# A change to a kernel

A Trainium2 kernel in raw Bass. Each change is traced through the code before it is run; then its result is given, and at the end why.

## The inputs

From the reference program:

~~~python
D_MODEL = 2048
BATCH = 1
SEQ = 256
DEPTH = 2
HEAD_DIM = 128
N_HEADS = D_MODEL // HEAD_DIM
BLOCK = 128
GRID_W = 64
ROW_WIN = 8
COL_WIN = 16
A_HEADS = N_HEADS // 2
B_HEADS = N_HEADS // 2
DIFF_QK_DIM = HEAD_DIM // 2
LAMBDA_INIT = 0.2
C_HEADS = N_HEADS // 2
C_PATTERNS = ((128, 1), (512, 4), (2048, 16))
C_GROUPS = len(C_PATTERNS)
D_HEADS = N_HEADS // 2
D_KV_HEADS = D_HEADS // 4
D_HALF_WINDOW = 128
ROPE_THETA = 500000.0
ROPE_FRACTION = 4
RMS_EPS = 1e-6
NEG_INF = -1e30
EVEN_IN_WIDTHS = (
    A_HEADS * HEAD_DIM, A_HEADS * HEAD_DIM, A_HEADS * HEAD_DIM, A_HEADS * HEAD_DIM,
    B_HEADS * 2 * DIFF_QK_DIM, B_HEADS * 2 * DIFF_QK_DIM, B_HEADS * HEAD_DIM, B_HEADS * HEAD_DIM,
)
EVEN_OUT = A_HEADS * HEAD_DIM + B_HEADS * HEAD_DIM
ODD_OUT = C_HEADS * HEAD_DIM + D_HEADS * HEAD_DIM
kernel_name = "hybrid_natten_diff_dilated_swa_encoder"
_drawn_inputs = setup_inputs
def setup_inputs(seed: int = 0) -> dict:
    key = jax.random.key(seed)
    ks = jax.random.split(key, 16)
    d = D_MODEL
    def nrm(k, shape, scale):
        return jax.random.normal(k, shape, jnp.float32) * scale
    even_in = sum(EVEN_IN_WIDTHS)
    odd_in = sum(ODD_IN_WIDTHS)
    return {
        "x": nrm(ks[0], (BATCH, SEQ, D_MODEL), 1.0),
        "l0_pre_g": 1.0 + nrm(ks[1], (d,), 0.05),
        "l0_w_in": nrm(ks[2], (d, even_in), d ** -0.5),
        "l0_rpb": nrm(ks[3], (A_HEADS, 2 * ROW_WIN - 1, 2 * COL_WIN - 1), 0.5),
        "l0_lam_q1": nrm(ks[4], (DIFF_QK_DIM,), 0.1),
        "l0_lam_k1": nrm(ks[5], (DIFF_QK_DIM,), 0.1),
        "l0_lam_q2": nrm(ks[6], (DIFF_QK_DIM,), 0.1),
        "l0_lam_k2": nrm(ks[7], (DIFF_QK_DIM,), 0.1),
        "l0_subln_g": 1.0 + nrm(ks[8], (HEAD_DIM,), 0.05),
        "l0_w_out": nrm(ks[9], (EVEN_OUT, d), EVEN_OUT ** -0.5),
        "l0_post_g": 1.0 + nrm(ks[10], (d,), 0.05),
        "l1_pre_g": 1.0 + nrm(ks[11], (d,), 0.05),
        "l1_w_in": nrm(ks[12], (d, odd_in), d ** -0.5),
        "l1_sink": nrm(ks[13], (D_HEADS,), 1.0),
        "l1_w_out": nrm(ks[14], (ODD_OUT, d), ODD_OUT ** -0.5),
        "l1_post_g": 1.0 + nrm(ks[15], (d,), 0.05),
    }
def setup_inputs(seed=0):
    import zlib
    import numpy as np
    out = dict(_drawn_inputs(seed))
    spreads = {}
    factors = {'l1_sink': 8.0}
    for name, (base, spread) in spreads.items():
        noise = np.random.default_rng([zlib.crc32(name.encode()), seed]).standard_normal(out[name].shape)
        drawn = base * np.exp(spread * noise) if base else spread * noise
        out[name] = jnp.asarray(drawn.astype(out[name].dtype))
    for name, factor in factors.items():
        out[name] = (out[name] * factor).astype(out[name].dtype)
    return out
~~~

## The kernel

This version passes the check below. Parts that the changes do not touch are left out, as marked.

~~~python
from contextlib import ExitStack
import numpy as np
import concourse.bass as bass
from concourse import mybir
ALU = mybir.AluOpType
ACT = mybir.ActivationFunctionType
AX_X = mybir.AxisListType.X
F32 = mybir.dt.float32
F32R = mybir.dt.float32r
P = 128
SEQ = 256
D_MODEL = 2048
NT = SEQ // P
KT = D_MODEL // P
NB = 512
CK = 4
CHUNKS = KT // CK
HEAD = 128
UH = NB // HEAD
# ... lines 20 to 25 stand in the diff
QK_DMAS = 16 * QUADS * QUADS
NEG = -1.0e30
EPS = 1e-6
OUT_BLOCKS = D_MODEL // NB
GRID_W = 64
ROWS = SEQ // GRID_W
RPB_R, RPB_C = 15, 31
# ... lines 33 to 36 left out
CREDITED = ("o_full", "o_taken", "probs_turned", "pt_ready", "probs_ready", "unit_done", "o_squared", "roped")
BODIES = (5, 8)
LAYER_CHUNKS = [n * BODY + CHUNKS + OUT_BLOCKS * CHUNKS for n in BODIES]
CHUNK0 = (0, LAYER_CHUNKS[0])
# ... lines 41 to 61 left out
class Unit:
    def __init__(self, kind, layer, body, index, step=0, mask=None):
        self.kind, self.layer, self.mask = kind, layer, mask
# ... lines 65 to 75 left out
    def at(self, j):
# ... lines 77 to 80 left out
        return [j for j in range(self.heads) if h - self.at(j) in offsets]
ATTENTION = [
    ("A", 0, 1, 0, 1, None), ("A", 0, 2, 1, 1, None), ("B", 0, 3, 2, 1, None), ("B", 0, 4, 3, 1, None),
# ... lines 84 to 90 stand in the diff
        def sem(name):
            return ctx.enter_context(nc.semaphore(name))
        credit = sb("credit", [P, len(CREDITED)])
        raw = sb("raw", [P, RAW, CK * NB])
        w_hi = sb("w_hi", [P, SPLIT, CK * NB], F32R)
        w_lo = sb("w_lo", [P, SPLIT, CK * NB], F32R)
        act_hi = sb("act_hi", [P, KT, SEQ], F32R)
        act_lo = sb("act_lo", [P, KT, SEQ], F32R)
        unit = sb("unit", [P, 3, NT, NB])
# ... lines 100 to 102 left out
        resid = sb("resid", [P, NT, D_MODEL])
# ... lines 104 to 113 left out
        scores = sb("scores", [P, 2, NT * SEQ])
        probs = sb("probs", [P, 2, NT * SEQ])
        pT = sb("pT", [P, 2 * SEQ])
# ... lines 117 to 122 left out
        unit_out = sb("unit_out", [P, NT, NB])
# ... lines 124 to 127 left out
        postg = sb("postg", [P, D_MODEL])
        preg = sb("preg", [P, 2, KT])
# ... lines 130 to 132 left out
        lame = sb("lame", [P, 2])
        neglam = sb("neglam", [P, 1])
        subg = sb("subg", [P, HEAD])
# ... lines 136 to 141 stand in the diff
        warm = sb("warm", [P, 1])
        std = sb("std", [P, NT])
        pre_r = sb("pre_r", [P, NT])
        post_r = sb("post_r", [P, NT])
# ... lines 146 to 157 left out
        wexp = sb("wexp", [P, 2, 8])
        wsum = sb("wsum", [P, 8])
        row_sum = sb("row_sum", [P, 32])
# ... lines 161 to 168 stand in the diff
        probs_flat = probs[:, :, :].rearrange("p a n -> p (a n)")
        unit_out_flat = unit_out[:, :, :].rearrange("p t n -> p (t n)")
        blocks = postg[:, :].rearrange("p (j b n) -> p j b n", j=QUADS, b=2)
        acc = [[ctx.enter_context(nc.psum_tensor(f"acc{s}_{t}", [P, NB], F32)) for t in range(NT)]
               for s in range(3)]
# ... lines 174 to 180 stand in the diff
                 "probs_turned p_out p_in pt_ready o_full o_squared o_taken unit_done "
                 "m_new m_diff m_exp m_wsum m_scaled "
                 "pre_sq pre_sum pre_var pre_std pre_rdy lam_p lam_s lam_e bias_rdy "
# ... lines 184 to 190 stand in the diff
        def const(name):
            a, n = CONST_COLS[name]
            return cst[:, a:a + n]
# ... lines 194 to 207 left out
        def raw_quads(blk, rows=slice(0, P)):
            return qk_raw[rows, :, blk, :].rearrange("p a (n c) -> p a n c", c=QUAD)
        def turned_next(layer, u):
# ... lines 211 to 216 stand in the diff
        @block.sync
# ... lines 218 to 227 stand in the diff
                load_x(2 * c + 1)
            def load(at, i=0):
                if at >= ALL_CHUNKS:
                    return
                sp.wait_ge(S["lo_ready"], at + BODY * i - RAW + 1)
                if isinstance(i, int):
                    src = weights[at + BODY * i]
                else:
                    src = weights[bass.ds(sp.snap(i * BODY + at), 1)].rearrange("a p n -> p (a n)")
                sp.dma_start(raw[:, at % RAW, :], src).then_inc(landed[at % RAW], 16)
            def gather(index):
                sp.wait_ge(S["qk_turned"], index + 1)
                for a in range(QUADS):
                    for j in range(QUADS):
                        sp.dma_start(qk_raw[j * QUAD:(j + 1) * QUAD, a, :, :], blocks[a * QUAD:(a + 1) * QUAD, j, :, :]).then_inc(
                            S["qk_in"], 16)
            def move_probs(u, j):
                n = (NT if u.kind == "G" else NT * NT) * QUAD
                sp.wait_ge(S["probs_turned"], u.head(j) + 1)
                sp.dma_start(p_moved[j, :, :, :, 0:n].rearrange("j a k n -> (a k) j n"),
                             p_blocks[:, 0:QUADS * n].rearrange("p (j n) -> p j n", j=QUADS)).then_inc(S["p_out"], 16)
                sp.wait_ge(S["p_out"], 16 * u.plain(j) + 16)
# ... lines 250 to 267 left out
            for t in range(NT):
                for n in range(OUT_BLOCKS):
                    cols = slice(n * NB, (n + 1) * NB)
                    sp.wait_ge(x_new[t], OUT_BLOCKS + n + 1)
                    sp.dma_start(out[t * P:(t + 1) * P, cols], resid[:, t, cols]).then_inc(S["out_sent"], 16)
            sp.wait_ge(S["out_sent"], 16 * NT * OUT_BLOCKS)
        @block.gpsimd
# ... lines 275 to 281 stand in the diff
            pool.dma_start(subg[:, :], subln.partition_broadcast(P)).then_inc(S["vecs_in"], 16)
            pool.dma_start(sinkb[:, :], sink.partition_broadcast(P)).then_inc(S["vecs_in"], 16)
            for h in range(8):
                for t in range(NT):
                    for half in range(2):
                        r = 2 * t + half
                        src = bass.AP(rpb.tensor, h * RPB_R * RPB_C + (7 - r) * RPB_C + 15 - (GRID_W - 1),
                                      [[1, GRID_W], [RPB_C, ROWS], [1, GRID_W]])
                        at = (h * NT + t) * SEQ
                        pool.dma_start(bias_in[half * 64:half * 64 + 64, at:at + SEQ].rearrange(
                            "p (j k) -> p j k", j=ROWS), src).then_inc(bias_in_two[h // 2], 16)
            def rotate(u, k, blk, cols, group):
# ... lines 294 to 304 left out
                count = 2 * (u.index - 2) + k
                pool.tensor_tensor(rc, v[whole], cos.to_broadcast(shape), ALU.mult).then_inc(S["rope_a"], 1)
                pool.tensor_tensor(rs[first], v[second], sin[first].to_broadcast(shape[:3] + [h]),
                                   ALU.mult).then_inc(S["rope_a"], 1)
                pool.tensor_tensor(rs[second], v[first], sin[second].to_broadcast(shape[:3] + [h]),
                                   ALU.mult).then_inc(S["rope_a"], 1)
                pool.wait_ge(S["rope_a"], 3 * count + 3)
                pool.tensor_tensor(v[whole], rc, rs, ALU.add).then_inc(S["roped"], 1)
            pool.wait_ge(S["consts_in"], 16)
            for layer in range(2):
                for u, _, _ in loops(pool, layer):
                    if u is None or u.kind == "A":
                        continue
                    turns = ((0, NB), (1, NB), (2, 2 * HEAD)) if u.kind == "D" else ((0, NB), (1, NB))
# ... lines 319 to 326 left out
                if layer == 0:
                    pool.wait_ge(S["qk_in"], QK_DMAS * UNITS[0])
                    pool.dma_start(postg[:, :], post_g[0].partition_broadcast(P)).then_inc(S["postg_in"], 16)
                    pool.wait_ge(S["map1_full"], 2 * UH)
                    for t in range(NT):
                        pool.dma_start(resid[:, t, :], x_perm[t * P:(t + 1) * P, :]).then_inc(S["resid_in"], 16)
            pool.wait_ge(S["masked"], UH * 10)
            pool.dma_start(postg[:, :], post_g[1].partition_broadcast(P)).then_inc(S["postg_in"], 16)
        @block.tensor
        def _(pe):
            def products(g, buf, places, tiles, first, done=None, lower=None):
                if places[0] == (0, 0):
                    pe.wait_ge(S["lo_ready"], g + 1)
                terms = [(kk, t, act_hi, w) for kk, t in places for w in (w_hi, w_lo)]
                terms += [(kk, t, act_lo, w_hi) for kk, t in places]
                for n, (kk, t, a, w) in enumerate(terms):
                    if lower is not None and n == 2 * len(places):
                        pe.wait_ge(S["turn_taken"], lower)
                    kt = first + kk
# ... lines 346 to 350 left out
            def half_chunk(g, buf, half, tiles, first, lower=None):
                products(g, buf, [(kk, t) for kk in (2 * half, 2 * half + 1) for t in range(NT)], tiles, first,
                         S["chunk_used"] if half == 1 else None, lower)
            def tile_chunk(g, buf, t, tiles, first, lower=None, first_done=None):
# ... lines 355 to 371 stand in the diff
                for n, src in enumerate(srcs):
                    m = nc.tensor.transpose(bank[f % 2][:, n * P:(n + 1) * P], src, ident[:, :])
# ... lines 374 to 384 left out
            def turn_shared_k(u):
                pe.wait_ge(S["roped"], CREDIT + 2 * (u.index - 2) + 3)
# ... lines 387 to 390 left out
            def score(u, j):
# ... lines 392 to 400 left out
                for t in range(NT):
                    mine = t * UH + j % UH
                    if u.kind == "G":
                        cols = slice(t * P, (t + 1) * P)
# ... lines 405 to 433 left out
            def turn_probs(u, j):
# ... lines 435 to 438 left out
                for t in range(NT):
                    for k in range(NT):
                        w, at = SEQ, (t * NT + k) * P
                        m = nc.tensor.transpose(X[:, at:at + P], p[:, t * w + k * P:t * w + (k + 1) * P], ident[:, :])
                m.then_inc(S["probs_turned"], 1)
            def weigh(u, j):
                pe.wait_ge(S["pt_ready"], u.head(j) + 1)
                if j == 0:
                    pe.wait_ge(S["proj_ready"], PROJ0[u.layer] + 3 * u.body)
# ... lines 448 to 457 left out
            def attention(u, h):
# ... lines 459 to 470 left out
                    for j in u.stages(h, 1):
                        score_map(u, j, 1)
# ... lines 473 to 478 stand in the diff
                for u, b, i in loops(pe, layer):
                    for h in range(2 * BODY):
                        s, half = divmod(h, 2)
                        blk, c = divmod(s, CHUNKS)
# ... lines 483 to 490 stand in the diff
                            elif layer == 1:
                                pe.wait_ge(S["y_scaled"], (3, 4, 2)[blk])
                        if layer == 0 and u is None and s == 0:
                            first_products(half)
                        elif layer == 0 and u is None and s < CHUNKS:
                            half_chunk(s, s % SPLIT, half, acc[0], c * CK, lower=h + 1)
                        elif u is None and s < CHUNKS:
# ... lines 498 to 504 left out
                for s in range(CHUNKS + len(OUT_ORDER) - 2):
                    n, c = (-1, s) if s < CHUNKS else OUT_ORDER[s - CHUNKS]
                    tiles = acc[0 if n < 0 else OUT_SET[n]]
                    for half in range(2):
# ... lines 509 to 513 left out
                            turn_mix(layer, k, 1)
                        if half == 0 and c == 0:
                            if n < 3:
                                pe.wait_ge(S["proj_ready"], PROJ0[layer] + 3 * B + n - 1)
                            else:
                                pe.wait_ge(S["y_scaled"], OUT_BLOCKS * layer + 1)
                        if half == 0 and s >= CHUNKS:
                            pe.wait_ge(S["turn_taken"], 16 * layer + 8 + 2 * (c + 1))
                        half_chunk(g0 + s, (g0 + s) % SPLIT, half, tiles, c * CK)
                for t in range(NT):
                    for s in range(CHUNKS + len(OUT_ORDER) - 2, CHUNKS + len(OUT_ORDER)):
# ... lines 525 to 527 left out
                        tile_chunk(g0 + s, (g0 + s) % SPLIT, t, acc[OUT_SET[n]], c * CK,
                                   first_done=S["tile_done"] if c == CHUNKS - 1 else None)
        @block.scalar
        def _(act):
# ... lines 532 to 544 stand in the diff
                    act.wait_ge(S["chunk_used"], at + BODY * i - SPLIT + 1)
                nc.scalar.activation(w_hi[:, at % SPLIT, :], raw[:, at % RAW, :], ACT.Copy).then_inc(S["hi_ready"], 1)
            def take(chunks, blk, dst):
                act.wait_ge(S["chunk_used"], chunks)
                for t in range(NT):
                    m = nc.scalar.activation(dst[:, t, :], acc[blk][t][:, :], ACT.Copy, scale=pre_r[:, t:t + 1])
                m.then_inc(S["proj_ready"], 1)
            def exps(u, j):
# ... lines 553 to 564 left out
                if u.kind == "D":
                    nc.scalar.activation(sinke[:, 2 * j:2 * j + 2], negm[:, 2 * j:2 * j + 2], ACT.Exp,
                                         bias=sinkb[:, j:j + 1]).then_inc(S["sink_ready"], 1)
# ... lines 568 to 575 left out
            def split_qk_hi(u):
                act.wait_ge(S["qk_in"], QK_DMAS * u.index + QK_DMAS)
                if u.kind == "B":
                    act.wait_ge(S["q_zeroed"], 1)
                    for c in range(2):
                        rows = slice(64 * c, 64 * c + 64)
# ... lines 582 to 630 left out
            def turned(f, layer):
                if f < 8:
                    act.wait_ge(x_in[f], 16)
                    for kt in (2 * f, 2 * f + 1):
                        m = nc.scalar.activation(act_hi[:, kt, :], xT[:, kt, :], ACT.Copy, scale=preg[:, 0, kt:kt + 1])
                    m.then_inc(S["turn_hi"], 1)
                    return
                act.wait_ge(S["turn_full"], f + 1 - 8)
                if 16 <= f < 24:
                    c, t = START[f - 16]
                    for kk in range(CK):
                        kt = c * CK + kk
                        m = nc.scalar.activation(act_hi[:, kt, t * P:(t + 1) * P], bank[f % 2][:, kk * P:(kk + 1) * P],
                                                 ACT.Copy, scale=preg[:, 1, kt:kt + 1])
                    m.then_inc(S["turn_hi"], 1)
                    return
                for n in range(2):
                    kt = 2 * (f % 8) + n
                    src, dst = bank[f % 2][:, n * SEQ:(n + 1) * SEQ], act_hi[:, kt, :]
                    if layer == 0:
                        m = nc.scalar.activation(dst.rearrange("p (c b a) -> p c b a", c=4, b=4),
                                                 src.rearrange("p (a b c) -> p c b a", b=4, c=4), ACT.Copy)
# ... lines 653 to 670 stand in the diff
            act.dma_start(ident[:, :], identity).then_inc(S["ident_in"], 16)
# ... lines 672 to 695 stand in the diff
                        if u is None and 1 <= 2 * s + 1 <= 6:
                            turned(16 * layer + 2 * s + 2, layer)
                        split_hi(CHUNK0[layer] + BODY * b + s + 2, i)
                        attention(u, 2 * s + 1)
# ... lines 700 to 713 stand in the diff
                def out_squares(n, t, sem_done, count):
                    act.wait_ge(sem_done, count)
                    if t == 0:
                        act.wait_ge(S["y_sq"], NT * (OUT_BLOCKS * layer + n))
# ... lines 718 to 725 stand in the diff
                        take(g0, 2, unit[:, 2, :, :])
                        if layer == 0:
                            act.wait_ge(S["rs_v"], 1)
                            nc.scalar.activation(bstd[:, :], row_sum[:, 16:32], ACT.Sqrt).then_inc(S["rs_s"], 1)
                    if s == CHUNKS:
                        take(g0 + CHUNKS, 0, unit_out)
                    if s in OUT_SLOTS:
                        for t in range(NT):
                            out_squares(OUT_SLOTS.index(s), t, S["chunk_used"], g0 + s)
                    if s == LAST:
                        nc.scalar.activation(warm[:, :], pre_ss[:, 0, 0:1], ACT.Sqrt)
                        out_squares(OUT_BLOCKS - 1, 0, S["tile_done"], layer + 1)
                        out_root(0)
                    if s in TURN_SLOTS:
                        c = TURN_SLOTS.index(s)
                        turned(16 * layer + 8 + 2 * c, layer)
                        turned(16 * layer + 9 + 2 * c, layer)
                    if s in GATE_SLOTS:
# ... lines 744 to 746 left out
                        else:
                            act.wait_ge(S["gate_u"], CHUNKS * layer + c)
                        src = unit_out_flat if c == 3 else unit[:, c, :, :].rearrange("p t n -> p (t n)")
                        if c >= 2:
                            act.wait_ge(S["proj_ready"], PROJ0[layer] + 3 * BODIES[layer] + c - 2)
                        nc.scalar.activation(scores_flat, src, ACT.Tanh, scale=0.5).then_inc(S["tanh_done"], 1)
# ... lines 753 to 758 left out
        @block.vector
        def _(dve):
# ... lines 761 to 778 stand in the diff
                                                           act_hi[:, kt, :].bitcast(F32), ALU.mult, ALU.subtract)
                    m.then_inc(S["turn_taken"], 1)
                    return
                if 16 <= f < 24:
                    c, t = START[f - 16]
                    tile = slice(t * P, (t + 1) * P)
                    for kk in range(CK):
                        kt = c * CK + kk
                        m = nc.vector.scalar_tensor_tensor(act_lo[:, kt, tile], bank[f % 2][:, kk * P:(kk + 1) * P],
                                                           preg[:, 1, kt:kt + 1], act_hi[:, kt, tile].bitcast(F32),
                                                           ALU.mult, ALU.subtract)
                    m.then_inc(S["turn_taken"], 1)
                    return
                for n in range(2):
                    kt = 2 * (f % 8) + n
                    src, hi, lo = bank[f % 2][:, n * SEQ:(n + 1) * SEQ], act_hi[:, kt, :].bitcast(F32), act_lo[:, kt, :]
                    if layer == 0:
                        m = nc.vector.tensor_tensor(lo.rearrange("p (c b a) -> p c b a", c=4, b=4),
                                                    src.rearrange("p (a b c) -> p c b a", b=4, c=4),
                                                    hi.rearrange("p (c b a) -> p c b a", c=4, b=4), ALU.subtract)
                    else:
                        m = nc.vector.tensor_tensor(lo, src, hi, ALU.subtract)
                m.then_inc(S["turn_taken"], 1)
            def turn_qk(layer, index):
                if layer == 0 and index < 2:
                    dve.wait_ge(S["proj_ready"], PROJ0[0] + 3 * index + 2)
                else:
                    dve.wait_ge(S["roped"], CREDIT + 2 * (index - 2) + 2)
# ... lines 807 to 975 left out
            def gate(layer, c):
                n = CHUNKS * layer + c
                src = unit_out_flat if c == 3 else unit[:, c, :, :].rearrange("p t n -> p (t n)")
# ... lines 979 to 981 left out
                nc.vector.scalar_tensor_tensor(probs_flat, scores_flat, 1.0, src, ALU.add, ALU.mult).then_inc(S["gate_u"], 1)
# ... lines 983 to 985 left out
                for t in range(NT):
                    for hh in range(UH):
                        o = mix[:, t, c * NB + hh * HEAD:c * NB + (hh + 1) * HEAD]
                        k = 8 * c + 2 * hh + t
                        m = nc.vector.scalar_tensor_tensor(o, o, row_scale[:, k:k + 1],
# ... lines 991 to 1011 stand in the diff
                    dve.wait_ge(S["resid_in"], 16 * NT)
                for n in blocks:
# ... lines 1014 to 1019 stand in the diff
                nc.vector.tensor_tensor(lamp[:, :, :], lv[:, :, 0, :], lv[:, :, 1, :], ALU.mult).then_inc(S["lam_p"], 1)
                dve.wait_ge(S["lam_p"], 1)
                nc.vector.reduce_sum(lams[:, :], lamp[:, :, :], AX_X).then_inc(S["lam_s"], 1)
                nc.vector.tensor_scalar(negsink[:, :], sinkb[:, :], -1.0, None, ALU.mult)
# ... lines 1024 to 1052 stand in the diff
                            turned(16 * layer + 2 * s + 2, layer)
                        if s == TURN and turned_next(layer, u) is not None:
                            turn_qk(layer, turned_next(layer, u))
# ... lines 1056 to 1060 left out
                        if layer == 0 and u is None and s >= BODY - UH:
                            pair = s - (BODY - UH)
                            dve.wait_ge(bias_in_two[pair], 16 * 2 * 2 * NT)
# ... lines 1064 to 1071 left out
                for s in range(CHUNKS + len(OUT_ORDER)):
                    if s == 0:
# ... lines 1074 to 1082 left out
                        nc.vector.reciprocal(row_scale[:, 0:n], row_sum[:, 0:n]).then_inc(S["rs_rdy"], 1)
                    if s == 2 and layer == 0:
                        dve.wait_ge(S["rs_s"], 1)
                        nc.vector.reciprocal(row_scale[:, 16:32], bstd[:, :]).then_inc(S["rs_rdy"], 1)
                    if s in OUT_SLOTS:
                        n = OUT_SLOTS.index(s)
# ... lines 1089 to 1097 stand in the diff
                        c = TURN_SLOTS.index(s)
                        turned(16 * layer + 8 + 2 * c, layer)
                        turned(16 * layer + 9 + 2 * c, layer)
# ... lines 1101 to 1124 left out
    for layer, (half, order) in enumerate(((8, np.arange(SEQ)), (16, tok))):
# ... lines 1126 to 1150 left out
def kernel(**inputs):
# ... lines 1152 to 1154 left out
    order = token_order()
    rows = x["x"].reshape(SEQ, D_MODEL)
    per_k = lambda g: g.reshape(KT, P).T
# ... lines 1158 to 1164 stand in the diff
        "pre_g": np.stack([per_k(x["l0_pre_g"]), per_k(x["l1_pre_g"])], 1),
        "post_g": np.stack([x["l0_post_g"], x["l1_post_g"]]),
        "rpb": x["l0_rpb"][:, :, ::-1].reshape(-1),
# ... lines 1168 to 1180 left out
~~~

## The check

Each version is built for the chip and then run in the instruction-level simulator with its race detector on. The run must end, and the outputs must be finite and agree with the reference within bounds. A version can fail by a data race, a semaphore race, a deadlock, NaN or inf, wrong values, a read of memory that it has not written, or a refusal by the build. The simulator fills memory that was never written with NaN and refuses most reads of bytes that still belong to an earlier tile.

## Change 1, to the kernel above

~~~diff
--- before.py
+++ after.py
@@ -20,6 +20,8 @@
 BODY = 3 * CHUNKS
 RAW = 4
 SPLIT = 3
+ROOT = (6, 5)
+WARM = 10
 QUAD = 32
 QUADS = P // QUAD
 TURN = 10
@@ -84,7 +86,7 @@
     ("W", 1, 1, 4, 2, "mask_w"), ("G", 1, 3, 6, 2, "mask_g1"), ("G", 1, 5, 8, 2, "mask_g2"),
     ("D", 1, 7, 10, 1, "mask_d"),
 ]
-def build(nc, weights, x_turned, x_nat, x_perm, consts, identity, pre_g, post_g, rpb, lam, subln, sink, out):
+def build(nc, weights, x_turned, x_perm, consts, identity, pre_g, post_g, rpb, lam, subln, sink, out):
     with ExitStack() as ctx:
         def sb(name, shape, dt=F32):
             return ctx.enter_context(nc.sbuf_tensor(name, shape, dt))
@@ -136,6 +138,7 @@
         sinkb = sb("sinkb", [P, 8])
         negsink = sb("negsink", [P, 8])
         pre_ss = sb("pre_ss", [P, NT, 4])
+        ones = sb("ones", [P, 1])
         y_ss = sb("y_ss", [P, NT, OUT_BLOCKS])
         ss = sb("ss", [P, NT])
         var = sb("var", [P, NT])
@@ -161,8 +164,9 @@
         row_scale = sb("row_scale", [P, 32])
         bstd = sb("bstd", [P, 16])
         xT = resid[:, :, :].rearrange("p t (k n) -> p (t k) n", n=SEQ)
-        x_halves = [[postg[:, 0:1024], postg[:, 1024:]],
-                    [v[:, :, :].rearrange("p a n -> p (a n)") for v in (scores, probs)]]
+        squares = [unit[:, blk, :, :].rearrange("p t n -> p (t n)") for blk in range(3)] + [
+            unit_out[:, :, :].rearrange("p t n -> p (t n)")]
+        by_row = scores[:, :, :].rearrange("p a n -> p (a n)")[:, 0:3 * SEQ].rearrange("p (b n) -> p b n", n=SEQ)
         bias_in = mix[:, :, :].rearrange("p t n -> p (t n)")
         bias_a = resid[:, :, :].rearrange("p t n -> p (t n)")
         scores_flat = scores[:, :, :].rearrange("p a n -> p (a n)")
@@ -174,7 +178,7 @@
         bank = [ctx.enter_context(nc.psum_tensor(f"bank_{n}", [P, NB], F32)) for n in ("x", "y")]
         X, Y = bank
         names = ("ident_in consts_in preg_in vecs_in resid_in postg_in out_sent "
-                 "nat_in first_in first_hi first_lo hi_ready lo_ready chunk_used tile_done proj_ready roped rope_a "
+                 "x_hi first_hi first_lo warm_in ones_in row_sums row_full hi_ready lo_ready chunk_used tile_done proj_ready roped rope_a "
                  "turn_full turn_hi turn_taken qk_turned qk_in qk_hi qk_ready k_full k_split k_ready g_ready "
                  "s_full masked maxed negm_ready probs_ready sink_ready "
                  "map0_full map1_full map0_max map1_max map0_neg map1_neg map0_exp map1_exp b_inv b_w b_scaled "
@@ -184,7 +188,9 @@
                  "y_sq y_scaled y_sum y_var y_std y_rdy "
                  "rs_v rs_s rs_rdy tanh_done gate_u gate_done q_zeroed").split()
         S = {n: sem(n) for n in names}
-        x_in = [sem(f"x_in{h}") for h in range(2 * CHUNKS)]
+        x_first = [sem(f"x_first{kt}") for kt in range(CK)]
+        w_first = [sem(f"w_first{kt}") for kt in range(CK - 1)]
+        x_in = {h: sem(f"x_in{h}") for h in range(2, 2 * CHUNKS)}
         x_new = [sem(f"x_new{t}") for t in range(NT)]
         landed = [sem(f"landed{i}") for i in range(RAW)]
         bias_in_two = [sem(f"bias_in_two{i}") for i in range(UH)]
@@ -211,6 +217,8 @@
             first, end = (0, UNITS[0]) if layer == 0 else (UNITS[0], UNITS[1])
             at = first if u is None else u.index + 1
             return None if u is not None and (u.kind == "D" or layer == 0 and at == end) else at
+        def turns(f):
+            return f - 1
         def split_units(u):
             return u.index - 4 if u.kind == "D" else u.index
         block = ctx.enter_context(nc.Block())
@@ -218,10 +226,10 @@
         def _(sp):
             def load_x(h):
                 sp.dma_start(xT[:, 2 * h:2 * h + 2, :], x_turned[:, 2 * h:2 * h + 2, :]).then_inc(x_in[h], 16)
-            for half in range(2):
-                load_x(half)
-                cols = slice(half * CK * NB // 2, (half + 1) * CK * NB // 2)
-                sp.dma_start(raw[:, 0, cols], weights[0][:, cols]).then_inc((S["first_in"], landed[0])[half], 16)
+            for kt in range(CK):
+                sp.dma_start(xT[:, kt, :], x_turned[:, kt, :]).then_inc(x_first[kt], 16)
+                sp.dma_start(raw[:, 0, kt * NB:(kt + 1) * NB], weights[0][:, kt * NB:(kt + 1) * NB]).then_inc(
+                    (w_first + landed)[kt], 16)
             for c in range(1, RAW):
                 sp.dma_start(raw[:, c, :], weights[c]).then_inc(landed[c], 16)
                 load_x(2 * c)
@@ -275,7 +283,7 @@
         def _(pool):
             for n, name in enumerate(CREDITED):
                 pool.memset(credit[:, n:n + 1], 0.0).then_inc(S[name], CREDIT)
-            pool.wait_ge(x_in[-1], 16)
+            pool.wait_ge(x_in[2 * CHUNKS - 1], 16)
             pool.dma_start(cst[:, :], consts).then_inc(S["consts_in"], 16)
             pool.dma_start(lamv[:, :, :].rearrange("p a b -> p (a b)"), lam.partition_broadcast(P)).then_inc(
                 S["vecs_in"], 16)
@@ -355,17 +363,37 @@
                 products(g, buf, [(kk, t) for kk in range(CK)], tiles, first,
                          S["chunk_used"] if t == 1 else first_done, lower)
             def first_products(half):
-                for a, w, sem_ready, count in ((act_hi, w_hi, ("first_hi", "hi_ready")[half], 1),
-                                               (act_hi, w_lo, ("first_lo", "lo_ready")[half], 1),
-                                               (act_lo, w_hi, "turn_taken", half + 1)):
-                    pe.wait_ge(S[sem_ready], count)
-                    for kt in (2 * half, 2 * half + 1):
+                pair = (2 * half, 2 * half + 1)
+                for kt in pair:
+                    pe.wait_ge(S["x_hi"], kt + 1)
+                    for w, part in ((w_hi, "hi"), (w_lo, "lo")):
+                        if kt < CK - 1:
+                            pe.wait_ge(S["first_" + part], kt + 1)
+                        else:
+                            pe.wait_ge(S[part + "_ready"], 1)
                         for t in range(NT):
-                            m = nc.tensor.matmul(acc[0][t][:, :], a[:, kt, t * P:(t + 1) * P],
-                                                 w[:, 0, kt * NB:(kt + 1) * NB],
-                                                 start=(kt == 0 and a is act_hi and w is w_hi), stop=False)
+                            nc.tensor.matmul(acc[0][t][:, :], act_hi[:, kt, t * P:(t + 1) * P], w[:, 0, kt * NB:(kt + 1) * NB],
+                                             start=(kt == 0 and w is w_hi), stop=False)
+                pe.wait_ge(S["turn_taken"], half + 1)
+                for kt in pair:
+                    for t in range(NT):
+                        m = nc.tensor.matmul(acc[0][t][:, :], act_lo[:, kt, t * P:(t + 1) * P],
+                                             w_hi[:, 0, kt * NB:(kt + 1) * NB], start=False, stop=False)
                 if half == 1:
                     m.then_inc(S["chunk_used"], 1)
+            def warm_up():
+                pe.wait_ge(S["warm_in"], 1)
+                for _ in range(WARM):
+                    nc.tensor.matmul(X[:, 0:P], pT[:, 0:P], pT[:, 0:P], start=True, stop=True)
+            def sum_over_rows():
+                pe.wait_ge(S["ident_in"], 16)
+                pe.wait_ge(S["row_sums"], 2)
+                pe.wait_ge(S["ones_in"], 1)
+                for t in range(NT):
+                    for n in range(3):
+                        m = nc.tensor.matmul(X[:, t:t + 1], by_row[:, n, t * P:(t + 1) * P], ones[:, :],
+                                             start=(n == 0), stop=(n == 2))
+                m.then_inc(S["row_full"], 1)
             def turn(f, srcs):
                 if f >= 2:
                     pe.wait_ge(S["turn_taken"], f - 1)
@@ -473,6 +501,7 @@
                 if not u.by_blocks:
                     for j in u.stages(h, 3):
                         turn_probs(u, j)
+            warm_up()
             for layer in range(2):
                 if layer == 1:
                     turn_x(1)
@@ -483,13 +512,19 @@
                         if u is None and h < 8:
                             if layer == 1 and 1 <= h <= 6:
                                 turn_x(h + 1)
-                            pe.wait_ge(S["turn_hi"], 16 * layer + h + 1)
+                            if layer == 1 or h >= 2:
+                                pe.wait_ge(S["turn_hi"], turns(16 * layer + h))
                         attention(u, h)
+                        if layer == 0 and u is None and h == 2 * ROOT[0]:
+                            sum_over_rows()
                         if c == 0 and half == 0:
                             if u is not None:
                                 pe.wait_ge(S["proj_ready"], PROJ0[layer] + 3 * (b + i) + blk - 2)
                             elif layer == 1:
-                                pe.wait_ge(S["y_scaled"], (3, 4, 2)[blk])
+                                if blk == 1:
+                                    pe.wait_ge(S["y_rdy"], NT)
+                                else:
+                                    pe.wait_ge(S["y_scaled"], (3, None, 2)[blk])
                         if layer == 0 and u is None and s == 0:
                             first_products(half)
                         elif layer == 0 and u is None and s < CHUNKS:
@@ -516,7 +551,7 @@
                             if n < 3:
                                 pe.wait_ge(S["proj_ready"], PROJ0[layer] + 3 * B + n - 1)
                             else:
-                                pe.wait_ge(S["y_scaled"], OUT_BLOCKS * layer + 1)
+                                pe.wait_ge(S["y_scaled"], (OUT_BLOCKS - 1) * layer + 1)
                         if half == 0 and s >= CHUNKS:
                             pe.wait_ge(S["turn_taken"], 16 * layer + 8 + 2 * (c + 1))
                         half_chunk(g0 + s, (g0 + s) % SPLIT, half, tiles, c * CK)
@@ -531,14 +566,6 @@
         def _(act):
             def split_hi(at, i=0):
                 if at >= ALL_CHUNKS:
-                    return
-                if at == 0:
-                    act.wait_ge(S["first_in"], 16)
-                    nc.scalar.activation(w_hi[:, 0, 0:CK * NB // 2], raw[:, 0, 0:CK * NB // 2], ACT.Copy).then_inc(
-                        S["first_hi"], 1)
-                    act.wait_ge(landed[0], 16)
-                    nc.scalar.activation(w_hi[:, 0, CK * NB // 2:], raw[:, 0, CK * NB // 2:], ACT.Copy).then_inc(
-                        S["hi_ready"], 1)
                     return
                 act.wait_ge(landed[at % RAW], 16 * (at // RAW + 1) + (16 * BODY // RAW) * i)
                 if at >= SPLIT:
@@ -653,18 +680,23 @@
                     else:
                         m = nc.scalar.activation(dst, src, ACT.Copy)
                 m.then_inc(S["turn_hi"], 1)
-            def pre_squares(layer, t):
-                if layer == 1 and t == 0:
+            def squares_of_turned(half):
+                if half == 0:
+                    for f in range(2, 2 * CHUNKS):
+                        act.wait_ge(x_in[f], 16)
+                for n in (2 * half, 2 * half + 1):
+                    m = nc.scalar.activation(squares[n], xT[:, n * CK:(n + 1) * CK, :].rearrange("p k n -> p (k n)"),
+                                             ACT.Square)
+                m.then_inc(S["pre_sq"], 1)
+            def squares_of_new(t):
+                if t == 0:
                     act.wait_ge(S["gate_done"], CHUNKS)
                     for tile in range(NT):
                         act.wait_ge(x_new[tile], OUT_BLOCKS)
                 if t == 1:
-                    act.wait_ge(S["pre_sq"], 2 * layer + 1)
-                if layer == 0 and t == 0:
-                    act.wait_ge(S["nat_in"], 16 * 2 * NT)
+                    act.wait_ge(S["pre_sq"], NT + 1)
                 for n, junk in enumerate((unit_out_flat, unit[:, 2, :, :].rearrange("p t n -> p (t n)"))):
-                    src = x_halves[t][n] if layer == 0 else resid[:, t, n * 1024:(n + 1) * 1024]
-                    m = nc.scalar.activation(junk, src, ACT.Square,
+                    m = nc.scalar.activation(junk, resid[:, t, n * 1024:(n + 1) * 1024], ACT.Square,
                                              accum_out=pre_ss[:, t, n:n + 1])
                 m.then_inc(S["pre_sq"], 1)
             act.dma_start(preg[:, :, :], pre_g).then_inc(S["preg_in"], 16)
@@ -672,24 +704,31 @@
             act.wait_ge(S["o_full"], CREDIT)
             nc.scalar.activation(warm[:, :], credit[:, 0:1], ACT.Copy)
             act.wait_ge(S["preg_in"], 16)
-            turned(0, 0)
+            for kt in range(CK):
+                act.wait_ge(x_first[kt], 16)
+                nc.scalar.activation(act_hi[:, kt, :], xT[:, kt, :], ACT.Copy, scale=preg[:, 0, kt:kt + 1]).then_inc(
+                    S["x_hi"], 1)
+                act.wait_ge((w_first + landed)[kt], 16)
+                nc.scalar.activation(w_hi[:, 0, kt * NB:(kt + 1) * NB], raw[:, 0, kt * NB:(kt + 1) * NB], ACT.Copy).then_inc(
+                    S["first_hi" if kt < CK - 1 else "hi_ready"], 1)
             for layer in range(2):
                 if layer == 0:
-                    split_hi(0)
-                turned(16 * layer + 1, layer)
-                if layer == 0:
                     split_hi(1)
+                else:
+                    turned(17, 1)
                 for u, b, i in loops(act, layer):
                     for s in range(BODY):
-                        if s in ((5, 8) if u is None else (0, 4, 8)):
-                            blk = (2, 0, 1)[s // CHUNKS]
-                            if u is None and s == 5:
+                        takes = ({ROOT[layer] + 1: 0, max(ROOT[layer] + 2, 2 * CHUNKS): 1} if u is None else
+                                 {0: 2, CHUNKS: 0, 2 * CHUNKS: 1})
+                        if s in takes:
+                            blk = takes[s]
+                            if u is None and blk == 0:
                                 act.wait_ge(S["pre_rdy"], layer + 1)
                             if u is not None and s == 0:
                                 act.wait_ge(S["o_full"], u.head(0))
                             if u is not None and s > 0:
                                 act.wait_ge(S["qk_turned"], u.index + 1)
-                            take(CHUNK0[layer] + BODY * (b + i) + s // CHUNKS * CHUNKS, blk, unit[:, blk, :, :])
+                            take(CHUNK0[layer] + BODY * (b + i) + (blk + 1) % 3 * CHUNKS, blk, unit[:, blk, :, :])
                         if u is None and 1 <= 2 * s <= 6:
                             turned(16 * layer + 2 * s + 1, layer)
                         attention(u, 2 * s)
@@ -700,14 +739,9 @@
                         if layer == 0 and u is None and s == 10:
                             act.wait_ge(S["lam_s"], 1)
                             nc.scalar.activation(lame[:, :], lams[:, :], ACT.Exp).then_inc(S["lam_e"], 1)
-                        if layer == 0 and u is None and s == 0:
-                            for t in range(NT):
-                                for n in range(2):
-                                    act.dma_start(x_halves[t][n], x_nat[t * P:(t + 1) * P, n * 1024:(n + 1) * 1024]
-                                                  ).then_inc(S["nat_in"], 16)
                         if u is None and s in (3, 4):
-                            pre_squares(layer, s - 3)
-                        if u is None and s == 4:
+                            (squares_of_turned, squares_of_new)[layer](s - 3)
+                        if u is None and s == ROOT[layer]:
                             act.wait_ge(S["pre_var"], layer + 1)
                             nc.scalar.activation(std[:, :], var[:, :], ACT.Sqrt).then_inc(S["pre_std"], 1)
                 g0 = CHUNK0[layer] + BODY * BODIES[layer]
@@ -718,8 +752,10 @@
                     nc.scalar.activation(probs[:, t, :], acc[OUT_SET[n]][t][:, :], ACT.Square,
                                          accum_out=y_ss[:, t, n:n + 1]).then_inc(S["y_sq"], 1)
                 def out_root(t):
-                    act.wait_ge(S["y_var"], NT * layer + t + 1)
-                    nc.scalar.activation(std[:, t:t + 1], var[:, t:t + 1], ACT.Sqrt).then_inc(S["y_std"], 1)
+                    act.wait_ge(S["y_var"], layer + 1)
+                    act.wait_ge(S["y_sq"], NT * (OUT_BLOCKS * layer + OUT_BLOCKS - 1) + t + 1)
+                    nc.scalar.activation(std[:, t:t + 1], y_ss[:, t, OUT_BLOCKS - 1:], ACT.Sqrt, scale=1.0 / D_MODEL,
+                                         bias=var[:, t:t + 1]).then_inc(S["y_std"], 1)
                 for s in range(CHUNKS + len(OUT_ORDER)):
                     if s == 0:
                         act.wait_ge(S["o_full"], CREDIT + HEADS[layer])
@@ -761,18 +797,11 @@
             def split_lo(at, i=0):
                 if at >= ALL_CHUNKS:
                     return
-                if at == 0:
-                    for n, (sem_hi, sem_lo) in enumerate((("first_hi", "first_lo"), ("hi_ready", "lo_ready"))):
-                        cols = slice(n * CK * NB // 2, (n + 1) * CK * NB // 2)
-                        dve.wait_ge(S[sem_hi], 1)
-                        nc.vector.tensor_tensor(w_lo[:, 0, cols], raw[:, 0, cols], w_hi[:, 0, cols].bitcast(F32),
-                                                ALU.subtract).then_inc(S[sem_lo], 1)
-                    return
                 dve.wait_ge(S["hi_ready"], at + BODY * i + 1)
                 nc.vector.tensor_tensor(w_lo[:, at % SPLIT, :], raw[:, at % RAW, :],
                                         w_hi[:, at % SPLIT, :].bitcast(F32), ALU.subtract).then_inc(S["lo_ready"], 1)
             def turned(f, layer):
-                dve.wait_ge(S["turn_hi"], f + 1)
+                dve.wait_ge(S["turn_hi"], turns(f))
                 if f < 8:
                     for kt in (2 * f, 2 * f + 1):
                         m = nc.vector.scalar_tensor_tensor(act_lo[:, kt, :], xT[:, kt, :], preg[:, 0, kt:kt + 1],
@@ -991,21 +1020,21 @@
                                                            probs[:, t, hh * HEAD:(hh + 1) * HEAD], ALU.mult, ALU.mult)
                 m.then_inc(S["gate_done"], 1)
             def scale_out(layer, n, t):
-                dve.wait_ge(S["y_sq"], NT * (OUT_BLOCKS * layer + n) + t + 1)
                 return nc.vector.tensor_tensor(mix[:, t, n * NB:(n + 1) * NB], acc[OUT_SET[n]][t][:, :],
                                                postg[:, n * NB:(n + 1) * NB], ALU.mult)
+            def sum_of_three(layer):
+                dve.wait_ge(S["y_sq"], NT * (OUT_BLOCKS * layer + OUT_BLOCKS - 1))
+                nc.vector.reduce_sum(ss[:, :], y_ss[:, :, 0:OUT_BLOCKS - 1], AX_X).then_inc(S["y_sum"], 1)
+                dve.wait_ge(S["y_sum"], layer + 1)
+                nc.vector.tensor_scalar(var[:, :], ss[:, :], 1.0 / D_MODEL, EPS, ALU.mult, ALU.add).then_inc(S["y_var"], 1)
             def post_norm(layer, t):
-                count, one = NT * layer + t + 1, slice(t, t + 1)
-                dve.wait_ge(S["y_sq"], NT * (OUT_BLOCKS * layer + OUT_BLOCKS - 1) + t + 1)
-                nc.vector.reduce_sum(ss[:, one], y_ss[:, t, :], AX_X).then_inc(S["y_sum"], 1)
-                dve.wait_ge(S["y_sum"], count)
-                nc.vector.tensor_scalar(var[:, one], ss[:, one], 1.0 / D_MODEL, EPS, ALU.mult,
-                                        ALU.add).then_inc(S["y_var"], 1)
-                m = scale_out(layer, OUT_BLOCKS - 1, t)
-                if t == NT - 1:
-                    m.then_inc(S["y_scaled"], 1)
-                dve.wait_ge(S["y_std"], count)
-                nc.vector.reciprocal(post_r[:, one], std[:, one]).then_inc(S["y_rdy"], 1)
+                if t == 0:
+                    dve.wait_ge(S["tile_done"], layer + 1)
+                else:
+                    dve.wait_ge(S["chunk_used"], CHUNK0[layer] + LAYER_CHUNKS[layer])
+                scale_out(layer, OUT_BLOCKS - 1, t)
+                dve.wait_ge(S["y_std"], NT * layer + t + 1)
+                nc.vector.reciprocal(post_r[:, t:t + 1], std[:, t:t + 1]).then_inc(S["y_rdy"], 1)
             def new_x(layer, t, blocks):
                 dve.wait_ge(S["y_rdy"], NT * layer + t + 1)
                 if layer == 0:
@@ -1014,6 +1043,14 @@
                     cols = slice(n * NB, (n + 1) * NB)
                     nc.vector.scalar_tensor_tensor(resid[:, t, cols], mix[:, t, cols], post_r[:, t:t + 1],
                                                    resid[:, t, cols], ALU.mult, ALU.add).then_inc(x_new[t], 1)
+            def sum_rows(half):
+                dve.wait_ge(S["pre_sq"], half + 1)
+                if half == 0:
+                    m = nc.vector.reduce_sum(by_row[:, 0, :], unit[:, 0:2, :, :].rearrange("p b t (h n) -> p n (b t h)", n=SEQ), AX_X)
+                else:
+                    for n in (2, 3):
+                        m = nc.vector.reduce_sum(by_row[:, n - 1, :], squares[n].rearrange("p (k n) -> p n k", n=SEQ), AX_X)
+                m.then_inc(S["row_sums"], 1)
             def small_things():
                 dve.wait_ge(S["vecs_in"], 16 * 3)
                 lv = lamv[:, :, :].rearrange("p (a b) n -> p a b n", a=2)
@@ -1024,29 +1061,45 @@
                 dve.wait_ge(S["lam_e"], 1)
                 nc.vector.scalar_tensor_tensor(neglam[:, :], lame[:, 1:2], -LAMBDA_INIT, lame[:, 0:1], ALU.add,
                                                ALU.subtract)
-            turned(0, 0)
+            nc.vector.memset(pT[:, 0:P], 0.0).then_inc(S["warm_in"], 1)
+            nc.vector.memset(ones[:, :], 1.0).then_inc(S["ones_in"], 1)
+            for kt in range(CK):
+                cols = slice(kt * NB, (kt + 1) * NB)
+                dve.wait_ge(S["first_hi" if kt < CK - 1 else "hi_ready"], kt + 1 if kt < CK - 1 else 1)
+                nc.vector.tensor_tensor(w_lo[:, 0, cols], raw[:, 0, cols], w_hi[:, 0, cols].bitcast(F32),
+                                        ALU.subtract).then_inc(S["first_lo" if kt < CK - 1 else "lo_ready"], 1)
+                dve.wait_ge(S["x_hi"], kt + 1)
+                m = nc.vector.scalar_tensor_tensor(act_lo[:, kt, :], xT[:, kt, :], preg[:, 0, kt:kt + 1],
+                                                   act_hi[:, kt, :].bitcast(F32), ALU.mult, ALU.subtract)
+                if kt % 2 == 1:
+                    m.then_inc(S["turn_taken"], 1)
             for layer in range(2):
                 if layer == 0:
-                    split_lo(0)
-                turned(16 * layer + 1, layer)
-                if layer == 0:
                     split_lo(1)
                 else:
+                    turned(17, 1)
                     new_x(0, 1, (2, 3))
                 for u, b, i in loops(dve, layer):
                     for s in range(BODY):
                         if u is None and 1 <= 2 * s <= 6:
                             turned(16 * layer + 2 * s + 1, layer)
                         attention(u, 2 * s)
-                        if u is None and s == 5:
-                            dve.wait_ge(S["pre_sq"], 2 * layer + 2)
-                            nc.vector.reduce_sum(ss[:, :], pre_ss[:, :, 0:2], AX_X).then_inc(S["pre_sum"], 1)
-                            dve.wait_ge(S["pre_sum"], layer + 1)
-                            nc.vector.tensor_scalar(var[:, :], ss[:, :], 1.0 / D_MODEL, EPS, ALU.mult,
+                        if layer == 0 and u is None and s in (4, 5):
+                            sum_rows(s - 4)
+                        if u is None and s == ROOT[layer]:
+                            if layer == 0:
+                                dve.wait_ge(S["row_full"], 1)
+                                total = X[:, 0:NT]
+                            else:
+                                dve.wait_ge(S["pre_sq"], NT + 2)
+                                nc.vector.reduce_sum(ss[:, :], pre_ss[:, :, 0:2], AX_X).then_inc(S["pre_sum"], 1)
+                                dve.wait_ge(S["pre_sum"], 1)
+                                total = ss[:, :]
+                            nc.vector.tensor_scalar(var[:, :], total, 1.0 / D_MODEL, EPS, ALU.mult,
                                                     ALU.add).then_inc(S["pre_var"], 1)
                         if u is not None and u.kind != "D":
                             attention(u, 2 * s + 1)
-                        if u is None and s == 5:
+                        if u is None and s == ROOT[layer] + 1:
                             dve.wait_ge(S["pre_std"], layer + 1)
                             nc.vector.reciprocal(pre_r[:, :], std[:, :]).then_inc(S["pre_rdy"], 1)
                         if u is None and 1 <= 2 * s + 1 <= 6:
@@ -1089,9 +1142,11 @@
                         if n == 0:
                             dve.wait_ge(S["postg_in"], 16 * (layer + 1))
                         for t in range(NT):
+                            dve.wait_ge(S["y_sq"], NT * (OUT_BLOCKS * layer + n) + t + 1)
                             m = scale_out(layer, n, t)
                         m.then_inc(S["y_scaled"], 1)
                     if s == LAST:
+                        sum_of_three(layer)
                         post_norm(layer, 0)
                         new_x(layer, 0, range(OUT_BLOCKS))
                     if s in TURN_SLOTS:
@@ -1158,7 +1213,6 @@
     arrays = {
         "weights": pack_weights((x["l0_w_in"], x["l1_w_in"]), (x["l0_w_out"], x["l1_w_out"])),
         "x_turned": rows.T.reshape(KT, P, SEQ).transpose(1, 0, 2),
-        "x_nat": rows,
         "x_perm": rows[order],
         "consts": constants(),
         "identity": np.eye(P, dtype=np.float32),
~~~

### Trace

1. The diff in order.
- Constants `ROOT`, `WARM`. `x_nat` and `x_halves` go. `ones` is new (4 bytes per partition). `squares` aliases `unit` and `unit_out`, and `by_row` aliases `scores`.
- Semaphores `x_hi`, `warm_in`, `ones_in`, `row_sums`, `row_full`, `x_first`, `w_first` are new. `nat_in` and `first_in` go. `x_in` becomes a dict with keys 2..7. `turns(f)` is f-1.
- SP loads chunk 0 in four pieces. PE gets a new `first_products`, `warm_up` and `sum_over_rows` (bank X), and new waits on `turn_hi`, `y_rdy` and `y_scaled`.
- ACT: per-kt start, `squares_of_turned`, later takes, and `out_root` with a bias.
- DVE: `sum_rows`, `sum_of_three`, a `post_norm` without a `y_sq` wait, memsets, per-kt start.

2. Do the startup counts match? `(w_first + landed)[kt]` gives w_first[0..2], then landed[0], each +16. ACT waits on the same list. `first_hi` reaches 3 and `hi_ready` 1. DVE waits 1, 2, 3 and then `hi_ready` 1, and gives `first_lo` 3 and `lo_ready` 1. PE waits `x_hi` kt+1 and the same counts. `turn_taken` rises at kt=1 and kt=3, to 2, so `half + 1` covers the two act_lo tiles it reads. SP refills raw slot 0 at `lo_ready` >= 1, after DVE's last raw piece, which itself followed ACT's reads. Only kt=0 with w_hi has start=True, once per acc bank. This agrees.

3. Is `turn_hi` off by one? f=0 and 1 no longer increment it. f=2 makes it 1 = turns(2), f=7 makes it 6, and f=16 makes it 15 = turns(16). PE skips h=0 and 1 in layer 0 only. `turn_taken` still counts f+1, as `lower=h + 1` expects (h=2: 3). A key below 2 of `x_in` is never used: `turned` starts at f=2, SP loads 2..7, and Pool asks for 7. Pool's own local `turns` tuple shadows nothing that Pool calls.

4. Is the sum over rows right? squares[n] holds kt 4n..4n+3, 4 x 256 = 1024 floats, one unit block. `unit[:, 0:2]` has strides b 1024, t 512, h 256, so `(b t h)` is a single stride of 256 and count 8. by_row 0 covers squares 0 and 1, and by_row 1 and 2 cover squares 2 and 3. The slice is 768 of 1024 floats. PE's stationary [P,128] times ones [P,1] sums over partitions into X[:, t], with 128 tokens in partitions. Both operands are F32 in SBUF. start at t=1 clears the bank's bits, but by the Trainium skill's PSUM page not its data, and the t=0 group is complete. The value is finite and equals the old sum of squares.

5. Who writes these aliases around it? ACT Squares read xT after x_first 0..3 and x_in 2..7. `pre_sq` 1 and 2 gate `sum_rows`, `row_sums` 2 gates PE, and `row_full` gates DVE's read of X. The take into unit block 0 at s=7 waits `pre_rdy`, which lies after that chain. Resid is rewritten by the bias work only from DVE s=10, after `row_full`. PE's next writing of X is `weigh` in unit 0, after projections whose take follows `pre_rdy`; for its first head `weigh` waits `proj_ready`.

6. Can the new order hang in layer 0? DVE s=4 waits for ACT s=3, whose split_hi(5) needs chunk_used 3. Chunk 2 needs lo_ready 3, from DVE s=0. DVE s=5 waits for ACT s=4, with split_hi(6) and chunk_used 4, fed by lo_ready 4 and turned(7) at s=3. PE at h=12 needs chunks 0..5, and split_lo(5) ran at DVE s=3. DVE s=6 then gets `row_full`. ACT ends s=6 on `pre_var` 1, DVE s=7 gets `pre_std`, and ACT s=7 gets `pre_rdy`. The cycle does not close.

7. Do the takes keep their chunk counts? (blk+1)%3*4 gives 4 for block 0, 8 for block 1, 0 for block 2, as s//4*4 did. In layer 1 ROOT is 5, so the takes fall at s=6 and s=8. `pre_sq` runs 3 and 4 there, matching NT+1 and NT+2. `pre_sum` is now raised only in layer 1, so waiting for 1 is right.

8. The tail norm. `y_scaled` now gets 3 per layer. The n=3 wait is 1, then 4, so it still points at the n=0 scaling of each layer. Layer 1 block 1 waits `y_rdy` 2, after both last scale_outs and, through `y_std`, after both ACT squares. `y_sum` and `y_var` rise once per layer, matching layer+1. sqrt(y3/D + (y0+y1+y2)/D + eps) is the old quantity. var is written once and both roots follow `y_var`.

9. Does `post_norm` read finished matmuls? For t=0 it waits `tile_done`, raised once per layer at c=3. For t=1 it waits chunk_used CHUNK0+LAYER_CHUNKS, the last chunk. The mix columns it overwrites were already transposed earlier in PE's order.

10. Are two engines now on one bank? `out_squares(3, 0, tile_done)` on ACT and `scale_out(layer, 3, 0)` on DVE both read acc[OUT_SET[3]][0] after the same increment. The removed `y_sq` wait used to order them, and t=1 is alike. Neither writes, so no value depends on order. The PSUM page of the Trainium skill says that two engines reading one bank and quadrant at once collide on silicon. Whether the race detector counts two reads is not settled by the printed lines. No read and write pair is exposed there: PE's next use of the bank waits `y_rdy`.

11. y_ss columns 0..2 are read by DVE while ACT writes column 3, which are disjoint bytes. The names listed stay below the 256 semaphores on the core, of which some are reserved. Lines that pass arrays to `build` are left out; `x_nat` is dropped from both visible ends.

12. Counts, sums and aliases agree, and no hang is found. The riskiest new access is DVE's `scale_out` of the last block beside ACT's Square of the same bank. It is read against read, with `tile_done` or `chunk_used` closing the PE side. The forecast is a pass, with a bank conflict as the main alternative.

Verdict before the run: it passes the check (chance of passing: 66 in 100).

### Result

The version read memory that it had not written, or went out of bounds.

~~~text
RuntimeError: Attempt to read data for sbuf tensor pre_ss (id: 43) accessed memory that's uninitialized
~~~

## Trying a fix

The message says that a read of `pre_ss` met bytes never written. Before the change, `pre_squares` filled `pre_ss[:, t, n:n + 1]` through `accum_out` in both layers. Now layer 0 calls `squares_of_turned`, whose Squares have no accumulator output; only `squares_of_new`, called in layer 1, writes `pre_ss`. Yet the output loop of layer 0 still reaches `if s == LAST:` and runs `nc.scalar.activation(warm[:, :], pre_ss[:, 0, 0:1], ACT.Sqrt)`, before any writer. DVE's `reduce_sum` of `pre_ss` is limited to layer 1 and follows `pre_sq` 4, so it is sound. The warming Sqrt needs a finite, non-negative source that is already written when it runs, in either layer. `credit[:, 0:1]` is Pool's zero, and ACT has already waited `o_full` for it at its start. Filling `pre_ss` instead would add work whose values nobody uses.

~~~diff
--- before.py
+++ after.py
@@ -770,5 +770,5 @@
                             out_squares(OUT_SLOTS.index(s), t, S["chunk_used"], g0 + s)
                     if s == LAST:
-                        nc.scalar.activation(warm[:, :], pre_ss[:, 0, 0:1], ACT.Sqrt)
+                        nc.scalar.activation(warm[:, :], credit[:, 0:1], ACT.Sqrt)
                         out_squares(OUT_BLOCKS - 1, 0, S["tile_done"], layer + 1)
                         out_root(0)
~~~

The same ACT program reads `credit[:, 0:1]` at its start behind `o_full` at `CREDIT`, and no printed line rewrites it, so the Sqrt of zero is initialized, finite and ordered. No count or space changes. The first fault stopped layer 0's tail, so the new `out_root`, `post_norm` and layer 1 waits may hide another one, above all ACT and DVE reading one accumulator bank together. Their counts agree in the code, which favours a pass. Chance of passing: 83 in 100.

The patched version failed with a data race.

~~~text
PsumBankConflict: PSUM bank conflict (core 0): Activation READ(acc1_0) and the earlier DVE READ(acc1_0) both use PSUM bank 2, partitions 0-31, and nothing orders them: the earlier instruction is DVE instruction #350 and engine Activation is only synchronized with DVE instructions through #346. Two engines may not access one 2048-byte PSUM bank within the same 32-partition quadrant at the same time, reads included and whether or not their bytes overlap (here partitions 0-127 on DVE and 0-127 on Activation): the bank is one single-ported RAM per partition and the hardware does not arbitrate. On trn2 the NEFF runs to completion and NRT reports TRAINIUM_NC_ERROR_TYPE_PSUM_COLLISION (NRT_EXEC_COMPLETED_WITH_ERR, code 1004), a colliding read can return corrupted data and a colliding Activation or DVE write is mostly dropped; measured for every pairing of a PE write, an Activation read or write and a DVE read or write in one block, clean across quadrants and across banks. Order the two with a semaphore wait, or put them on different banks. (neuron-cc's scheduler fences such pairs, in a pass
~~~

### A second try, on top of the first

The first fault is gone: the run no longer stops at `pre_ss`, and a second one that it hid shows, the pair that step 10 left open. The message, cut at its end, names two reads of `acc1_0`: DVE instruction #350 and a later Activation read, with Activation synchronized with DVE only through #346. `post_norm(layer, 0)` waits `tile_done` and runs `scale_out` on `acc[OUT_SET[3]][0]`; `out_squares` waits for the same increment and squares that bank. Change 1 took out the `y_sq` wait that put DVE behind ACT. For t=1 the wait on `chunk_used` leaves the same gap. DVE has to wait for `y_sq` at `NT * (OUT_BLOCKS * layer + OUT_BLOCKS - 1) + t + 1`; that Square itself follows the matmuls, so one wait replaces both branches. Holding ACT behind DVE instead would delay the root.

~~~diff
--- before.py
+++ after.py
@@ -1029,8 +1029,5 @@
                 nc.vector.tensor_scalar(var[:, :], ss[:, :], 1.0 / D_MODEL, EPS, ALU.mult, ALU.add).then_inc(S["y_var"], 1)
             def post_norm(layer, t):
-                if t == 0:
-                    dve.wait_ge(S["tile_done"], layer + 1)
-                else:
-                    dve.wait_ge(S["chunk_used"], CHUNK0[layer] + LAYER_CHUNKS[layer])
+                dve.wait_ge(S["y_sq"], NT * (OUT_BLOCKS * layer + OUT_BLOCKS - 1) + t + 1)
                 scale_out(layer, OUT_BLOCKS - 1, t)
                 dve.wait_ge(S["y_std"], NT * layer + t + 1)
~~~

The counts are 7 and 8 in layer 0, 15 and 16 in layer 1, each raised by the matching Square, so both tiles are read in turn. `sum_of_three` raises `y_var` before these waits, and neither Square needs anything that stands behind the wait for that same Square, so no cycle forms. `y_rdy` 2 still follows both `scale_out` reads before PE reuses the set. What remains is layer 1, which may not have run yet, and the left-out place of the second tile's root. Chance of passing: 86 in 100.

The patched version passed the check.

The passing run confirms both mends through both layers; neither the unpatched second tile nor the patched version on a chip was run. The `y_sq` wait cures the bank conflict by ordering the last block's Square and `scale_out` of the same bank, which the change had left unordered; that missing order was the fault itself. Summing three blocks early and the biased root stay. That t=1 had the same gap is likely, since its `out_squares` call is left out.

## Why change 1 failed

Two rules decide the case. The task's check refuses most reads of unwritten memory, the Sqrt's read of `pre_ss` among them; before the change, `pre_squares(0, t)` wrote the statistic in layer 0 ahead of the tail. The second rule is that of the PSUM page of the Trainium skill: two engines may not use one bank and quadrant at the same time, reads included. The wait that opened the old `post_norm` kept DVE's read behind ACT's Square.

No printed line reads the result in `warm`, so stale bytes there would alter no output on a chip, as far as the printed code shows; for that read only the checker objects. The bank conflict is different: colliding reads can return wrong data on a chip. The Sqrt at `s == LAST` probably serves to load its table set early; that purpose is not stated.

The trace in hindsight. Step 1 listed `squares_of_turned` but not that it replaces a writer of `pre_ss` in layer 0, and no step asked who still reads that array there. Step 7 checked the counts of `pre_sq` and `pre_sum`, not the array. The line at `s == LAST` is printed in the kernel above the diff and has no layer test.

Step 5 names the wrong slot for the bias work. The printed test `s >= BODY - UH` opens it at DVE s=8, not s=10, because `BODY` is 12 and `UH` is 4. That is still after DVE's wait for `row_full` at s=6, so no fault follows from it.

Step 10 found the second fault: the same bank, the same increment and the removed `y_sq` wait. It left open whether the race detector counts two reads, and the second run shows that it does. Its words "Neither writes, so no value depends on order" do not hold on a chip, where reads that collide can return wrong data. Given the page that the step itself cites, that was reason enough to forecast a failure.

Step 12 was right to call `scale_out` beside the Square a risk, but kept the bank conflict as only an alternative to a pass. The unchanged read of `pre_ss` merely failed first.

To carry over. When a change drops a buffer's writer in one layer or branch, search every remaining read of that buffer, including throwaway warm-up instructions in unchanged lines, and find a write that precedes each. When it drops a wait between two engines that read one PSUM bank in the same quadrant, and nothing else orders the two, treat the reads as a fault.
